# A change to a kernel

A Trainium2 kernel in Tile. Each change is traced through the code before it is run; then its result is given, and at the end why.

## The inputs

From the reference program:

~~~python
D_MODEL = 1024
BATCH = 1
SEQ = 256
DEPTH = 1
POOL_GROUPS = 4
POOL_WINDOWS = (2, 4, 8, 16)
POOL_GROUP_W = 128
POOL_W = POOL_GROUPS * POOL_GROUP_W
POOL_OUT_GROUP_W = D_MODEL // POOL_GROUPS
ATTN_HEADS = 16
HEAD_DIM = 64
ATTN_W = ATTN_HEADS * HEAD_DIM
Q_BLOCK = 128
N_BRANCH = 2
IN_W = POOL_W + 3 * ATTN_W + ATTN_HEADS + N_BRANCH * D_MODEL
PEER_HEADS = 8
N_KEYS = 128
N_EXPERTS = N_KEYS * N_KEYS
PEER_HALF = 128
PEER_KEY_DIM = 2 * PEER_HALF
PEER_TOPK = 16
TOK_CHUNK = 128
N_MOD = 6
EPS = 1e-6
NEG_INF = -1e30
DEPTH_2 = 2
N_A_LAYERS = DEPTH_2 // 2
N_B_LAYERS = DEPTH_2 - N_A_LAYERS
D_FF = 2816
RWKV_HEAD = 64
RWKV_HEADS = D_MODEL // RWKV_HEAD
LORA_DECAY = 64
LORA_AAA = 64
LORA_GATE = 160
RWKV_LN_EPS = 64e-5
N_SHIFT_MIX = 6
DIFF_HEAD = 64
DIFF_HEADS = D_MODEL // (2 * DIFF_HEAD)
DIFF_V_HEAD = 2 * DIFF_HEAD
NORM_EPS = 1e-6
SUBLN_EPS = 1e-5
_drawn_inputs = setup_inputs
def setup_inputs(seed=0):
    out = dict(first_inputs(seed))
    for name, value in second_inputs(seed + 1).items():
        if name != "x":
            out[name + "_2"] = value
    return out
def setup_inputs(seed=0):
    import zlib
    import numpy as np
    out = dict(_drawn_inputs(seed))
    spreads = {}
    factors = {'norm1_g': 3.675,
     'pool_scale': 4.824,
     'norm2_g': 8.656,
     'ffn_norm_2': 3.25,
     'mix_norm_2': 4.357,
     'rwkv_w1_2': 7.176,
     'rwkv_w2_2': 6.918,
     'rwkv_a0_2': 4.648,
     'rwkv_k_k_2': 64.0,
     'rwkv_k_a_2': 8.0,
     'rwkv_ln_g_2': 64.0,
     'rwkv_ln_b_2': 64.0,
     'kv_norm_2': 44.414,
     'k_norm_2': 52.389,
     'diff_q_norm_2': 64.0,
     'diff_subln_2': 64.0,
     'diff_lambda_2': 3.587}
    for name, (base, spread) in spreads.items():
        noise = np.random.default_rng([zlib.crc32(name.encode()), seed]).standard_normal(out[name].shape)
        drawn = base * np.exp(spread * noise) if base else spread * noise
        out[name] = __import__('jax').numpy.asarray(drawn.astype(out[name].dtype))
    for name, factor in factors.items():
        out[name] = (out[name] * factor).astype(out[name].dtype)
    return out
~~~

## The kernel

This version passes the check below. Parts that the changes do not touch are left out, as marked.

~~~python
import itertools
from contextlib import ExitStack
import numpy as np
import concourse.bass as bass
import concourse.tile as tile
from concourse import mybir
F32 = mybir.dt.float32
F32R = mybir.dt.float32r
BF16 = mybir.dt.bfloat16
F16 = mybir.dt.float16
U32 = mybir.dt.uint32
AF = mybir.ActivationFunctionType
ALU = mybir.AluOpType
AX = mybir.AxisListType
PSUM = bass.MemoryType.PSUM
T = 256
EO="l0 k1 k0 l1 r0 w0|K0 K1 R1 R0 P0 P1 P2 P3"
OS="iissiissisiissiisisisss"
RB={"i0": "C", "i1": "DE", "l0": "C", "l1": "DE", "c0": "C", "c1": "DE", "o": "AAB", "t": "AAB", "fv": "AAB", "fc": "C", "fg": "AAB", "f0": "C", "f1": "DE", "bo": "AAB", "p": "DE", "kq": "DE", "w": "C"}
OA="viiviviilitlitttiiicviLTcLcccTTccTccc"
OB="cocooocccfccfccOffcOOOFFppppFFqqrr"
KS=5
ASD=(0,2,4)
RAW = 5
BANK_BUFS = {"A": 2, "B": 1, "C": 3, "D": 1, "E": 1}
BANKS = {"g": "AAB", "s": "C", "n": "DE"}
PEER_BANKS = {"g": "A", "t": "BE", "s": "CCCD"}
D = 1024
NC = D // 128
NF = 2816
KF = NF // 128
def chained(*gens):
    for g in gens:
        yield from g
def weave(*gens):
    live = list(gens)
    while live:
        live = [g for g in live if next(g, live) is not live]
class Builder:
    def __init__(self, tc, ctx, a):
        self.tc, self.nc, self.ctx, self.a = tc, tc.nc, ctx, a
        self.uid = 0
        self.turn, self.banks = {}, BANKS
        self.const = ctx.enter_context(tc.tile_pool(name="const", bufs=1))
        self.slabs = ctx.enter_context(tc.tile_pool(name="slabs", bufs=1))
        self.ps = ctx.enter_context(tc.tile_pool(name="ps", bufs=1, space=PSUM))
        self.small = ctx.enter_context(tc.tile_pool(name="small", bufs=1))
        self.xs = ctx.enter_context(tc.tile_pool(name="xs", bufs=1))
        self.xpool = ctx.enter_context(tc.tile_pool(name="xres", bufs=1))
    def nm(self, s):
        self.uid += 1
        return f"{s}_{self.uid}"
    def bank(self, kind="g"):
        n = self.turn[kind] = self.turn.get(kind, -1) + 1
        tag = self.banks[kind][n % len(self.banks[kind])]
        return self.ps.tile([128, 512], F32, tag=tag, bufs=BANK_BUFS[tag], name=self.nm("bk" + tag))
# ... lines 57 to 61 left out
    def setup(self):
# ... lines 63 to 65 left out
        self.ident = self.load_const("ident")
        self.blk = self.load_const("blk")
        mask = self.load_const("mask")
        self.identb = self.const.tile([128, 128], BF16, name="identb")
        self.maskb = self.const.tile([128, 128], BF16, name="maskb")
        nc.vector.tensor_copy(self.identb, self.ident)
        nc.vector.tensor_copy(self.maskb, mask)
    def v(self, name, c):
        return self.vec[:, VEC[name], c:c + 1]
    def slab(self, src, n=1024, lo_eng=None):
# ... lines 76 to 80 left out
        nc.scalar.activation(hi[:, :n], raw[:, :n], AF.Copy)
        (lo_eng or nc.vector).tensor_tensor(lo[:, :n], raw[:, :n], hi[:, :n], op=ALU.subtract)
        return hi, lo
    def forget_slab(self):
# ... lines 85 to 91 left out
        nc.scalar.activation(v(hi), r, AF.Copy)
        nc.gpsimd.tensor_tensor(v(lo), r, v(hi), op=ALU.subtract)
        return hi, lo
    def mm3(self, out, slab, k0, kn, m, xh, xl, first, last, fresh=False):
        nc = self.nc
        hi, lo = slab
        h = hi[:, :kn * m].rearrange("p (k m) -> p k m", k=kn)
        l = lo[:, :kn * m].rearrange("p (k m) -> p k m", k=kn)
        order = [(w, x, i) for i in range(kn) for w, x in ((h, xh), (h, xl))] + [(l, xh, i) for i in range(kn)]
        if fresh:
            order = [(w, x, i) for w, x in ((h, xh), (l, xh), (h, xl)) for i in range(kn)]
        for n, (w, x, i) in enumerate(order):
            nc.tensor.matmul(out, w[:, i], x[k0 + i], start=first and n == 0, stop=last and n == 3 * kn - 1)
    def split(self, hi, lo, src):
        self.nc.scalar.activation(hi, src, AF.Copy)
        self.nc.vector.tensor_tensor(lo, src, hi, op=ALU.subtract)
    def lnexp(self, after):
        with self.tc.issue_after(after.ins):
# ... lines 110 to 115 left out
    def rsqrt(self, v, s):
# ... lines 117 to 119 left out
        for _ in range(2):
# ... lines 121 to 132 left out
    def progressive(self, pool, x, after):
        nc, ps, sq = self.nc, self.bank("s"), []
        self.lnexp(after)
        def squares(j):
            sq.append(pool.tile([128, 2, T], F32, tag="sqp", bufs=2, name=self.nm("sq")))
# ... lines 138 to 144 left out
    def sumsq_acc(self, pool, x, gname=None):
        nc, n = self.nc, 2 if gname else 1
        acc = []
        for c in range(NC):
# ... lines 149 to 154 left out
            else:
                acc.append(t)
# ... lines 157 to 164 left out
    def xsplit(self, x, gname, pool=None):
        nc = self.nc
        hs, ls = self.xtiles(pool)
        for c, (h, l) in enumerate(zip(hs, ls)):
            g = self.v(gname, c) if isinstance(gname, str) else gname[:, c:c + 1]
            nc.scalar.activation(h, x[:, c], AF.Copy, scale=g)
            nc.vector.scalar_tensor_tensor(l, x[:, c], g, h, op0=ALU.mult, op1=ALU.subtract)
        return hs, ls
    def ffn(self, x, i, final=None, shared=None, sums=False):
        nc, tc = self.nc, self.tc
        with tc.tile_pool(name=f"ffn{i}", bufs=1) as pool:
# ... lines 176 to 196 left out
            for j in range(KF // 2):
                banks = []
                for gu in range(2):
# ... lines 200 to 203 left out
                    banks.append(bk[:, :].rearrange("p (e t) -> p e t", e=2))
# ... lines 205 to 209 left out
                nc.vector.tensor_tensor(g, banks[0], rb, op=ALU.mult)
                last = nc.scalar.activation(g, g, AF.Silu)
                nc.vector.tensor_tensor(u, banks[1], rb, op=ALU.mult)
# ... lines 213 to 222 left out
            for mp in range(NC // 2):
                bk = self.bank("g")
                for e in range(2):
                    m = 2 * mp + e
                    o = bk[:, e * T:(e + 1) * T]
                    for k0 in range(0, KF, 8):
                        kn = min(8, KF - k0)
                        s = self.slab(w_out[m, :, k0:k0 + kn].rearrange("p k m -> p (k m)"), kn * 128)
                        self.mm3(o, s, k0, kn, 128, hh, hl, k0 == 0, k0 + kn == KF)
# ... lines 232 to 243 left out
    def mod_block(self, e, aside=False):
# ... lines 245 to 247 left out
        if aside:
            nc.gpsimd.tensor_tensor(raw, raw, self.cb, op=ALU.mult)
            nc.scalar.activation(raw, raw, AF.Copy, accum_out=self.mod[:, e:e + 1])
# ... lines 251 to 259 left out
    def modulated(self, pool, x, rstd, wsc, wsh):
        nc = self.nc
        hs, ls = self.xtiles()
        for c, (h, l) in enumerate(zip(hs, ls)):
# ... lines 264 to 271 left out
        bk = self.bank("g")
        for e in range(2):
            self.mm3(bk[:, e * T:(e + 1) * T], self.slab(src[b + e], lo_eng=lo_eng), 0, NC, 128, xh, xl, True, True)
        return bk[:, :].rearrange("p (e t) -> p e t", e=2)
    def tm_block(self, src, b, xh, xl):
        nc = self.nc
        bk = self.bank("g")
        for half in range(2):
            hi, lo = self.slab(src[b, half])
            h = hi[:, :].rearrange("p (k m) -> p k m", k=4)
            l = lo[:, :].rearrange("p (k m) -> p k m", k=4)
            for tt in range(2):
                o = bk[:, tt * 256:(tt + 1) * 256]
                for i in range(4):
                    k = half * 4 + i
                    xht, xlt = xh[k][:, tt * 128:(tt + 1) * 128], xl[k][:, tt * 128:(tt + 1) * 128]
                    nc.tensor.matmul(o, xht, h[:, i], start=k == 0 and tt == 0, stop=False)
                    nc.tensor.matmul(o, xlt, h[:, i], start=False, stop=False)
                    nc.tensor.matmul(o, xht, l[:, i], start=False, stop=k == 7 and tt == 1)
        return bk[:, :].rearrange("p (e t) -> p e t", e=2)
    def softmax_rows(self, pool, bk, n, w, rec_tag):
# ... lines 293 to 299 stand in the diff
        for i in range(n):
# ... lines 301 to 306 stand in the diff
        self.gain = self.small.tile([128, NC], F32, name="gain")
        with tc.tile_pool(name="front", bufs=1) as pool:
            self.cb = pool.tile([128, D], F32, name="cb")
            nc.scalar.dma_start(self.cb[:1], a["c"])
            self.ones2 = self.const.tile([128, T], F32, name="ones")
            self.ones = self.ones2[:, :128]
            nc.vector.memset(self.ones2, 1.0)
            for i in range(2):
                bk = self.bank("s")
                nc.tensor.matmul(bk, self.ones[:1], self.cb[:1, 512 * i:512 * i + 512], start=True, stop=True)
                nc.scalar.activation(self.cb[:, 512 * i:512 * i + 512], bk, AF.Copy)
            self.vec = self.load_const("vecs")
            x = self.new_x()
            for c in range(NC):
                nc.scalar.dma_start(x[:, c], a["xT"][:, c])
            self.setup()
            wpool = pool.tile([128, 4, 256], F32, name="wpool")
            icnt = pool.tile([128, 4, T], F32, name="icnt")
            fcon = pool.tile([128, 7 + 16], F32, name="fcon")
            rstd = self.rstd_from(pool, self.sumsq(pool, x), D, 1e-6)
            for c in range(NC):
# ... lines 328 to 345 left out
            def mod(n):
                for _ in range(n):
# ... lines 348 to 360 left out
            nc.vector.tensor_scalar(fz, f, fcon[:, 6:7], None, op0=ALU.add)
            nc.scalar.activation(fa, fz, AF.Abs)
            nc.scalar.activation(fa, fa, AF.Exp, scale=-1.0)
            fl = nc.scalar.activation(fa, fa, AF.Ln, bias=self.one_col)
            nc.vector.scalar_tensor_tensor(fa, fz, 0.0, fa, op0=ALU.min, op1=ALU.subtract)
            nc.vector.tensor_tensor_scan(F, self.ones2, fa, 0.0, op0=ALU.mult, op1=ALU.add)
            Fh = pool.tile([128, T], F32R, name="Fh")
            Fl = pool.tile([128, T], F32R, name="Fl")
            self.split(Fh, Fl, F)
            FA = pool.tile([128, T], F32R, name="FA")
            FB0 = pool.tile([128, T], F32, name="FB0")
            nc.vector.tensor_scalar(fz, Fh, fcon[:, 0:1], fcon[:, 2:3], op0=ALU.mult, op1=ALU.add)
            nc.vector.scalar_tensor_tensor(FA, Fl, fcon[:, 1:2], fz, op0=ALU.mult, op1=ALU.add)
            nc.vector.tensor_scalar(fa, Fh, fcon[:, 3:4], fcon[:, 5:6], op0=ALU.mult, op1=ALU.add)
            nc.vector.scalar_tensor_tensor(FB0, Fl, fcon[:, 4:5], fa, op0=ALU.mult, op1=ALU.add)
            with tc.issue_after(fl.ins):
                nc.scalar.dma_start(wpool, a["w_pool"])
                nc.scalar.dma_start(icnt, a["icnt"])
            for j in range(4):
                bk = pair(28, j)
                with tc.issue_after(fl.ins):
                    last = nc.scalar.activation(sgb[:, 2 * j:2 * j + 2], bk, AF.Sigmoid)
            pre = self.lnexp(last).ins
            y = [None] * NC
            def project(m):
                kk = pool.tile([128, 2, T], F32, tag="k", bufs=2, name=self.nm("k"))
                q = pool.tile([128, 2, T], F32, tag="q", bufs=2, name=self.nm("q"))
                v = pool.tile([128, 2, 256], F32, tag="v", bufs=2, name=self.nm("v"))
                nc.scalar.activation(kk, pair(12, m), AF.Copy)
                mod(1)
                nc.scalar.activation(q, pair(4, m), AF.Copy, scale=0.125)
                mod(1)
                nc.scalar.activation(v, self.tm_block(a["w_v"], m, xh, xl), AF.Copy)
                mod(2)
                return kk, q, v
            def attend(m, kk, q, v):
                FB = pool.tile([128, 4, T], F32R, tag="FB", bufs=2, name=self.nm("FB"))
# ... lines 398 to 439 stand in the diff
                y[2 * m], y[2 * m + 1] = t[:, 0], t[:, 1]
            kqv = project(0)
            for m in range(4):
                attend(m, *kqv)
                if m < 3:
                    kqv = project(m + 1)
            u = pool.tile([128, 4, T + 16], F32, name="u")
            u2 = pool.tile([128, 4, T + 16], F32, name="u2")
            pooled = pool.tile([128, 4, T], F32, name="pooled")
            nc.gpsimd.memset(u[:, :, :16], 0.0)
            nc.gpsimd.memset(u2[:, :, :16], 0.0)
            for j in range(2):
                bk = pair(0, j)
                nc.scalar.activation(u[:, 2 * j:2 * j + 2, 16:], bk, AF.Copy)
                nc.scalar.activation(pooled[:, 2 * j:2 * j + 2], bk, AF.Copy)
            src, dst = u, u2
            for s in range(4):
                d = 1 << s
                nc.vector.tensor_tensor(dst[:, s:, 16:], src[:, s:, 16:], src[:, s:, 16 - d:16 - d + T], op=ALU.add)
                t = pool.tile([128, T], F32, tag="pw", bufs=2, name=self.nm("pw"))
                nc.gpsimd.tensor_tensor(t, dst[:, s, 16:], icnt[:, s], op=ALU.mult)
                nc.gpsimd.tensor_tensor(pooled[:, s], t, pooled[:, s], op=ALU.subtract)
                src, dst = dst, src
            yh, yl = [], []
            for g in range(4):
                last = nc.scalar.activation(sga[:, 2 * g:2 * g + 2], pair(20, g), AF.Sigmoid)
                bk = self.bank("s")
                for e in range(2):
                    c = 2 * g + e
                    nc.tensor.matmul(bk[:, e * T:(e + 1) * T], wpool[:, g, e * 128:(e + 1) * 128], pooled[:, g],
                                     start=True, stop=True)
                    t = pool.tile([128, T], F32, tag="yt", bufs=3, name=self.nm("yt"))
                    nc.vector.scalar_tensor_tensor(t, bk[:, e * T:(e + 1) * T], self.v("pool_scale", c), sga[:, c],
                                                   op0=ALU.mult, op1=ALU.mult)
                    nc.vector.tensor_tensor(t, t, y[c], op=ALU.add)
                    h = pool.tile([128, T], F32R, tag=f"yh{c}", name=self.nm("yh"))
                    l = pool.tile([128, T], F32R, tag=f"yl{c}", name=self.nm("yl"))
                    self.split(h, l, t)
                    yh.append(h)
                    yl.append(l)
            mod(6 * NC)
            nc.vector.tensor_tensor(self.gain, self.vec[:, VEC["final_g"]], self.vec[:, VEC["ffn_norm0"]], op=ALU.mult)
            squares, total = self.progressive(pool, x, last)
            for j in range(4):
                if j:
                    bk = self.fm_pair(a["w_out"], 2 * j, yh, yl)
                else:
                    bk = self.bank("g")
                    slabs = [self.slab(a["w_out"][e]) for e in range(2)]
                    for k0, kn in ((0, KS), (KS, NC - KS)):
                        for e in range(2):
                            self.mm3(bk[:, e * T:(e + 1) * T], [t[:, k0 * 128:] for t in slabs[e]], k0, kn, 128, yh, yl,
# ... lines 492 to 502 left out
    def mm3_steps(self, out, slab, xh, xl, n=6):
# ... lines 504 to 506 left out
        for j, (w, x, i) in enumerate(order):
# ... lines 508 to 510 left out
    def peer(self, x, ss):
        nc, tc, a = self.nc, self.tc, self.a
        NI = 128
        HALF, QT = 64, 32
        TB = 16
        EXP_AT, SEL_AT = 13, 20
        self.banks, self.turn = PEER_BANKS, {}
        with tc.tile_pool(name="peer", bufs=1) as pool:
# ... lines 519 to 524 left out
            A = [None] * 4
            def quarter(q, p=pool, bufs=2):
                A[q] = p.tile([128, QT, T], F32, tag="A", bufs=bufs, name=self.nm("A"))
            def expert(n):
                o = 2 * n % QT
                return A[2 * n // QT][:, o:o + 2]
# ... lines 531 to 537 left out
            def u_run(lo, hi, lo_eng=None):
                for _ in chained(*(u_pair(n, lo_eng) for n in range(lo, hi))):
# ... lines 540 to 542 left out
            with tc.tile_pool(name="topk", bufs=1) as tp:
# ... lines 544 to 546 left out
                with tc.issue_after(self.modulate_end):
# ... lines 548 to 554 left out
                for j in range(8):
                    q = tp.tile([128, 2, T], F32, tag="q", bufs=2, name=self.nm("q"))
                    bk = self.fm_pair(a["w_query"], 2 * j, hh, hl, nc.gpsimd)
                    nc.scalar.activation(q, bk, AF.Copy)
# ... lines 559 to 564 left out
                    nc.scalar.activation(sc[:, :, 2 * j:2 * j + 2],
                                         b2[:, :].rearrange("p (t e n) -> p t e n", t=2, e=2), AF.Copy)
# ... lines 567 to 573 left out
                with tc.issue_after(self.modulate_end):
# ... lines 575 to 604 left out
                for r, p in ((0, af), (1, bf)):
                    o = tp.tile([128, 16, 16], F32, name=f"sel{r}")
                    for tt in range(2):
                        th = slice(8 * tt, 8 * tt + 8)
# ... lines 609 to 615 left out
                    sel.append(o)
                u_run(0, EXP_AT, nc.gpsimd)
                with tc.issue_after(u_pair.act.ins):
# ... lines 619 to 624 left out
                for src, dst, sc_ in ((sel[0], i1T, 1.0), (sel[1], i2T, 1.0), (ge, gT, 32768.0)):
                    bk = self.bank("s")
                    with tc.issue_after(u_pair.mm.ins):
                        for tt in range(2):
                            nc.tensor.transpose(bk[:, tt * 128:(tt + 1) * 128],
                                                src[:, 8 * tt:8 * tt + 8].rearrange("p h j -> p (h j)"), self.ident)
# ... lines 631 to 635 left out
            with tc.tile_pool(name="gate", bufs=1) as gpool:
                def gate(r):
                    for tb in range(T // TB):
                        ts = slice(tb * TB, (tb + 1) * TB)
                        hs = slice(tb * TB // 2, (tb + 1) * TB // 2)
# ... lines 641 to 651 left out
                        for h in range(0, TB, 8):
# ... lines 653 to 660 left out
                            for q in range(2):
                                w = A[2 * r + q][:, :, tb * TB + h:tb * TB + h + 8]
                                g = bk[:, :].rearrange("p (t i) -> p i t", t=8)[:, QT * q:QT * q + QT]
                                nc.vector.scalar_tensor_tensor(w, g, 1.0 / 32768.0, w, op0=ALU.mult, op1=ALU.mult)
                def v_pair(n):
# ... lines 666 to 682 left out
                    else:
                        for e in range(2):
                            for p, t in enumerate(terms(e)):
# ... lines 686 to 692 left out
                acc = [self.bank("s") for _ in range(4)]
                for _ in chained(*(v_pair(n) for n in range(q))):
# ... lines 695 to 698 left out
                for _ in chained(*(v_pair(n) for n in range(2 * q, 4 * q))):
# ... lines 700 to 705 left out
        self.banks, self.turn = BANKS, {}
# ... lines 707 to 726 left out
    def rwkv(self, x, ss):
        nc, tc, a = self.nc, self.tc, self.a
        self.banks = {**BANKS, **RB}
        LC = float(np.exp(-0.5))
        with tc.tile_pool(name="rwkv", bufs=1) as pool:
# ... lines 732 to 754 left out
            def mix(i, slots, first=False):
                hh, ll = (fmv(b8(s, F32R)) for s in slots)
                hs, ls = [], []
                for c in range(NC):
# ... lines 759 to 765 left out
                    if first:
                        nc.vector.scalar_tensor_tensor(H[:, c], x[:, c], self.v("mix_norm0", c), rstd,
                                                       op0=ALU.mult, op1=ALU.mult)
                        nc.scalar.activation(t, H[:, c], AF.Copy, scale=nmu[:, c:c + 1])
# ... lines 770 to 772 left out
                    nc.scalar.activation(hh[:, c], t, AF.Copy)
                    nc.gpsimd.tensor_tensor(ll[:, c], t, hh[:, c], op=ALU.subtract)
                    hs.append(hh[:, c])
                    ls.append(ll[:, c])
# ... lines 777 to 790 left out
            for g in range(4):
                cs = slice(2 * g, 2 * g + 2)
# ... lines 793 to 797 left out
            def kpair(j):
                bk = self.fm_pair(a["rk_k"], 2 * j, *xk)
                nc.scalar.activation(k[:, 2 * j:2 * j + 2], bk, AF.Copy)
# ... lines 801 to 803 left out
            def la():
                st["ta"] = lora1(a["rk_a1"], 64, mix(4, (9, 10)), AF.Copy, "ta")
            def w2a2():
                tw, ta = st["tw"], st["ta"]
                w2, a2 = wide(a["rk_w2"], 64), wide(a["rk_a2"], 64)
                for c in range(NC):
                    bk = self.bank("w")
                    cs = slice(c * 128, (c + 1) * 128)
# ... lines 812 to 815 left out
                pre = self.lnexp(last).ins
                st["pre"] = pre
# ... lines 818 to 823 left out
            pre, xr = st["pre"], st["xr"]
# ... lines 825 to 828 left out
            def keys(g):
                cs = slice(2 * g, 2 * g + 2)
                L, kk, sq, rv, rs = (t2(n) for n in ("acegi", "bdfhj", "fghij")[min(g, 2)])
                P, kr, ic = sw[:, cs], k[:, cs], sa[:, cs]
# ... lines 833 to 837 left out
                with tc.issue_after(pre):
                    for e in range(2):
                        nc.scalar.activation(kk[:, e], kr[:, e], AF.Copy, scale=self.v("rk_kk", 2 * g + e))
                    for e in range(2):
                        nc.vector.tensor_tensor_scan(L[:, e], rmask, P[:, e], 0.0, op0=ALU.mult, op1=ALU.add)
                        nc.gpsimd.tensor_scalar(t_[:, e], chunks(ic[:, e]), -1.0, self.v("rk_ka", 2 * g + e),
                                                op0=ALU.add, op1=ALU.mult)
                    self.rsq_block(kk, 0.0, 1.0, sq, rv, rs, mx=1e-24, kind="kq")
                    nc.vector.tensor_tensor(a_, ch(L[:, :]), ch(P), op=ALU.subtract)
                    nc.scalar.activation(P, L, AF.Exp, scale=-LC)
                    nc.scalar.activation(L, L, AF.Exp, scale=LC)
                    nc.scalar.activation(a_, a_, AF.Exp, scale=-LC)
                nc.gpsimd.tensor_copy(PC[:, cs], ch(P)[:, :, :, 63])
                nc.vector.tensor_tensor(kk, kk, rs, op=ALU.mult)
                nc.vector.scalar_tensor_tensor(a_, ch(kk[:, :]), -1.0, a_, op0=ALU.mult, op1=ALU.mult)
                nc.gpsimd.tensor_tensor(kk, kk, ic, op=ALU.mult)
                nc.vector.scalar_tensor_tensor(ch(kr), t_, 1.0, ch(kr), op0=ALU.add, op1=ALU.mult)
                for e in range(2):
                    for par in range(2):
                        ci = chunks(L[:, e])[:, par::2]
                        nc.vector.tensor_tensor(bk[:, e, par::2, 1 - par], chunks(kk[:, e])[:, par::2], ci, op=ALU.mult)
                        nc.gpsimd.tensor_tensor(bk[:, e, par::2, par], chunks(kr[:, e])[:, par::2], ci, op=ALU.mult)
            brow = [slice(32 * b, 32 * b + 32) for b in range(4)]
            flat = lambda t: t[:, :, :].rearrange("p h t -> p (h t)")
            def products(c):
                for e in range(2):
                    pr = slice(64 * e, 64 * e + 64)
                    bk = self.bank("p")
                    b5 = bk[:, :].rearrange("p (k a t) -> p k a t", k=4, a=2)
                    for ch in range(4):
                        nc.tensor.matmul(b5[:, ch].rearrange("p a t -> p (a t)"),
                                         BK[c][pr, ch].rearrange("p a t -> p (a t)"),
                                         AR[c][pr, ch].rearrange("p a t -> p (a t)"), start=True, stop=True)
# ... lines 871 to 873 left out
            def inverse(n):
# ... lines 875 to 894 left out
                for l in range(1, 5):
# ... lines 896 to 898 left out
                    nc.scalar.activation(T1, b1, AF.Copy)
# ... lines 900 to 905 left out
                for b in (0, 2):
# ... lines 907 to 911 left out
                    nc.scalar.activation(T2[brow[b + 1]], b1[brow[b + 1]], AF.Copy)
                yield
                for b in (0, 2):
# ... lines 915 to 919 left out
                    hs = slice(h0, h0 + 8)
                    nc.scalar.activation(X[brow[b], :, hs, 32:64], v4(b2[brow[b]]), AF.Copy)
# ... lines 922 to 924 left out
            def queries(j, xs):
# ... lines 926 to 936 left out
                nc.scalar.activation(bon[:, 2 * j:2 * j + 2], bb[:, :].rearrange("p (e t) -> p e t", e=2), AF.Copy)
            UVp, UV = [], []
            def values(j, xs):
                bk = self.tm_block(a["rk_v"], j, *xs)
                for par in range(2):
                    pr = slice(64 * par, 64 * par + 64)
                    nc.scalar.activation(UVp[par][pr, :, 4 * j:4 * j + 4],
                                         bk[pr].rearrange("p e (h i) -> p e h i", h=4), AF.Copy)
                yield
            PM = [None, None]
            def pm_tiles(A):
                PM[A] = [b8(s)[:, :].rearrange("p (k h t) -> p k h t", k=4, h=8) for s in ((13, 14), (5, 6))[A]]
            late = {}
            def gate_lora():
# ... lines 951 to 956 left out
                late["pre"] = self.lnexp(nc.scalar.activation(late["tgb"], bk[:32, :T], AF.Sigmoid)).ins
# ... lines 958 to 977 left out
            acts.update({"K": keys, "R": lambda j: queries(j, xr), "P": products})
# ... lines 979 to 982 left out
            for o in "is":
                for _ in env[o]:
                    pass
            def lookups(A):
                for cp in range(2):
                    bk = self.bank(("l0", "l1")[A])[:, :].rearrange("p (i q t) -> p i q t", q=2, i=4)
                    for par in range(2):
                        ch = 2 * cp + par
                        kr, br = slice(64 * par, 64 * par + 64), slice(64 * (1 - par), 128 - 64 * par)
                        for i in range(4):
                            for q in range(2):
                                h = 8 * A + 2 * i + q
                                nc.tensor.matmul(bk[br, i, q], PM[A][0][kr, ch, 2 * i + q], UV[ch][kr, h], start=True,
                                                 stop=True, tile_position=(64 * par, 64 * (1 - par)))
                        nc.scalar.activation(UV[ch][br, 8 * A:8 * A + 8], bk[br].rearrange("p i q t -> p (i q) t"),
                                             AF.Copy)
                    yield
            BT = [None, None]
            def transposed(A):
                BT[A] = b8((2, 12)[A])[:, :].rearrange("p (k c n) -> p k c n", k=4, c=4)
                for c in range(4 * A, 4 * A + 4):
                    t = t2(("ab", "hi")[A][c % 2], (4, 128))
# ... lines 1005 to 1007 left out
                    for ch in range(4):
                        nc.tensor.transpose(bk[:, ch * 128:(ch + 1) * 128], t[:, ch], self.ident)
                    nc.scalar.activation(BT[A][:, :, c % 4], bk[:, :].rearrange("p (k n) -> p k n", k=4), AF.Copy)
                    yield
            states = [[], []]
            def chain(A):
                S, kind = None, ("c0", "c1")[A]
                hp0 = 4 * A
                hold = [t[:, 4 * i:4 * i + 4] for t in (t2(n, (8, 64)) for n in ("cd", "fg")[A]) for i in range(2)]
                for ch in range(4):
                    par, cp = ch % 2, ch // 2
                    br = slice(64 * (1 - par), 128 - 64 * par)
                    u = UV[ch][br, 8 * A:8 * A + 8].rearrange("p (i q) t -> p i q t", q=2)
                    states[A].append(S)
                    if S is not None:
                        for q in range(2):
                            er = slice(64 * q, 64 * q + 64)
                            bk = self.bank(kind)[:, :T].rearrange("p (i t) -> p i t", i=4)
                            for i in range(4):
                                nc.tensor.matmul(bk[br, i], AR[hp0 + i][er, ch, 0], S[er, i], start=True, stop=True,
# ... lines 1028 to 1035 left out
                    nc.scalar.activation(u, bk[br], AF.Copy)
                    yield
                    if ch < 3:
                        bs = self.bank(kind)[:, :T].rearrange("p (i t) -> p i t", i=4)
                        for i in range(4):
                            for e in range(2):
                                nc.tensor.matmul(bs[64 * e:64 * e + 64, i], BT[A][:, ch, i, 64 * e:64 * e + 64],
                                                 UV[ch][:, 2 * (hp0 + i) + e], start=True, stop=True)
                        Sn, Sd = hold[ch], hold[3]
                        if S is None:
                            nc.vector.tensor_copy(Sn, bs)
                        else:
                            nc.gpsimd.tensor_tensor(Sd, S, PC[:, hp0:hp0 + 4, ch:ch + 1].to_broadcast([128, 4, 64]),
                                                    op=ALU.mult)
                            nc.vector.tensor_tensor(Sn, bs, Sd, op=ALU.add)
                        S = Sn
                        yield
            def outputs(A):
                hp0 = 4 * A
                for ch in range(4):
                    par, cp, S = ch % 2, ch // 2, states[A][ch]
                    by = self.bank("o")[:, :T].rearrange("p (i t) -> p i t", i=4)
                    ie = [(i, e, slice(64 * e, 64 * e + 64)) for i in range(4) for e in range(2)]
                    for i, e, er in ie:
                        nc.tensor.matmul(by[er, i], UV[ch][:, 2 * (hp0 + i) + e], PM[A][1][:, ch, 2 * i + e],
                                         start=i == 0, stop=S is None and i == 3)
                    for i, e, er in ie if S is not None else ():
                        nc.tensor.matmul(by[er, i], S[er, i], AR[hp0 + i][er, ch, 1], start=False, stop=i == 3)
                    nc.scalar.activation(Y[:, hp0:hp0 + 4, 64 * ch:64 * ch + 64], by, AF.Copy)
# ... lines 1065 to 1067 left out
            run = lambda g: [None for _ in g]
# ... lines 1069 to 1076 left out
            def finish(j):
                A = j // 2
                if j % 2 == 0:
                    tails[:] = [t[:, 1024 * k:1024 * k + 1024].rearrange("p (c t) -> p c t", c=4)
                                for t in [b8(i) for i in ((2, 13, 11), (5, 12, 14))[A]] for k in range(2)]
                    if A == 0:
# ... lines 1083 to 1085 left out
                        for i, t in enumerate(late["g2b"]):
                            nc.sync.dma_start(t, a["rk_g2"][128:, 512 * i:512 * i + 512])
                g2, g2b, tg, tgb = late["g2"], late["g2b"][A], late["tg"], late["tgb"]
                vb, yc, sq, v, s = (t[:, 2 * (j % 2):2 * (j % 2) + 2] for t in tails[:5])
                for par in range(2):
                    pr = slice(64 * par, 64 * par + 64)
                    bv = self.bank("fv")[:, :T].rearrange("p (e k t) -> p e k t", e=2, k=2)
                    for e in range(2):
                        for t in range(2):
                            h = 4 * j + 2 * e
                            nc.tensor.transpose(bv[:, e, t], UVp[par][pr, t, h:h + 2].rearrange("p h i -> p (h i)"),
                                                self.ident[pr, pr])
                    nc.scalar.activation(vb.rearrange("p e (k t) -> p e k t", k=4)[:, :, par::2], bv, AF.Copy)
                cs = slice(2 * j, 2 * j + 2)
# ... lines 1100 to 1106 left out
                for e in range(2):
                    fs = slice((2 * j + e) * 128, (2 * j + e + 1) * 128)
# ... lines 1109 to 1111 left out
                rs = self.rsq_block(bk, 64e-5, 64.0, sq, v, s, kind=("f0", "f1")[A])
# ... lines 1113 to 1117 left out
                for e in range(2):
                    c = 2 * j + e
                    self.split(yhh[:, c], yll[:, c], yc[:, e])
                    yh.append(yhh[:, c])
                    yl.append(yll[:, c])
                yield
            part = lambda i: self.out_part(x, a["rk_o"], i, yh, yl)
            p0 = part(0)
            env = {"c": chain(1), "o": outputs(0), "f": chained(finish(0), finish(1)), "p": p0, "O": outputs(1),
# ... lines 1127 to 1131 left out
        self.banks = BANKS
        return x
    def out_part(self, x, w, part, yh, yl, lo_eng=None):
        nc = self.nc
        k0, kn = ((0, 4), (4, 2), (6, 2))[part]
        n = 128 * kn
        m = 0
        for i in ((0, 1, 2, 3), (4, 5), (6, 7))[part]:
            hi, lo = self.slab(w[i], lo_eng=lo_eng)
            for o in range(0, 1024, 2 * n):
                bk = self.bank("g")
                for e in range(2):
                    es = slice(o + n * e, o + n * e + n)
                    self.mm3(bk[:, e * T:(e + 1) * T], (hi[:, es], lo[:, es]), k0, kn, 128, yh, yl, True, True)
# ... lines 1146 to 1155 left out
    def diff(self, x, kvh, kvl, kvr):
        nc, tc, a = self.nc, self.tc, self.a
        lam_init = 0.8 - 0.6 * float(np.exp(-0.3))
        with tc.tile_pool(name="diff", bufs=1) as pool:
            qn, kn = (pool.tile([128, NC, T], F32, name=n) for n in ("qn", "kn"))
# ... lines 1161 to 1167 left out
            for tt in range(2):
                nc.tensor.transpose(bk[:, tt * 128:(tt + 1) * 128], kvr[:, tt * 128:(tt + 1) * 128], self.ident)
            nc.vector.tensor_copy(rcol, bk[:, 0:T:128])
            def keys(m):
                self.norm_heads(pool, kn[:, 2 * m:2 * m + 2], self.fm_pair(a["w_k"], 2 * m, kvh, kvl), kvr,
                                self.v("heads_g", 0))
            def values(m):
                bk = self.tm_block(a["w_vs"], m, kvh, kvl)
                for tt in range(2):
                    nc.scalar.activation(v[:, tt, 256 * m:256 * m + 256], bk[:, tt], AF.Copy, scale=rcol[:, tt:tt + 1])
            def queries(m):
                self.norm_heads(pool, qn[:, 2 * m:2 * m + 2], self.fm_pair(a["w_q"], 2 * m, xh, xl), rstd, cols[:, 0:1])
            xh, xl = self.xsplit(x, "mix_norm1")
            keys(0)
            values(0)
            rstd = self.rstd_from(pool, self.sumsq_acc(pool, x)[:, 0], D, 1e-6)
            cols = pool.tile([128, 2], F32, name="cols")
            nc.vector.tensor_scalar(cols[:, 0:1], self.v("heads_g", 1), 0.125, None, op0=ALU.mult)
            nc.vector.tensor_scalar(cols[:, 1:2], self.v("heads_g", 2), 1.0 - lam_init, None, op0=ALU.mult)
            ls = pool.tile([128, 2], F32, name="ls")
            nl = pool.tile([128, 1], F32, name="nl")
            nc.vector.tensor_tensor(lam[:, 0:4:2], lam[:, 0:4:2], lam[:, 1:4:2], op=ALU.mult)
            nc.vector.tensor_reduce(ls, lam[:, 0:4:2], axis=AX.X, op=ALU.add)
            nc.scalar.activation(ls, ls, AF.Exp)
            nc.vector.tensor_tensor(nl, ls[:, 1:2], ls[:, 0:1], op=ALU.subtract)
            nc.vector.tensor_scalar(nl, nl, -lam_init, None, op0=ALU.add)
            abb = pool.tile([128, 384], BF16, name="abb")
            nc.vector.tensor_copy(abb, ab)
            ids = pool.tile([128, 8, 128], BF16, name="ids")
            for h in range(8):
# ... lines 1198 to 1216 stand in the diff
                for c in range(2):
                    h = 2 * m + c
                    tb = self.bank("n")
                    for i, P in ((0, P0), (1, P1)):
                        p, q = P[0][0][:, c], P[1][0][:, c]
                        nc.vector.tensor_scalar(p, p, P[0][1][:, c:c + 1], None, op0=ALU.mult)
                        nc.vector.scalar_tensor_tensor(p, q, P[1][1][:, c:c + 1], p, op0=ALU.mult, op1=ALU.add)
                        for s in range(i + 1):
                            o = 128 * i if s == 0 else 256
                            nc.tensor.transpose(tb[:, o:o + 128], p[:, 128 * s:128 * s + 128], self.ident)
                    pt = pool.tile([128, 384], F32, tag="pt", bufs=3, name=self.nm("pt"))
                    if c % 2:
                        nc.vector.tensor_copy(pt, tb[:, :384])
                    else:
                        nc.scalar.activation(pt, tb[:, :384], AF.Copy)
                    o = yb[:, c * T:(c + 1) * T]
                    vs = slice(128 * h, 128 * h + 128)
                    nc.tensor.matmul(o, v[:, 0, vs], pt[:, :256], start=True, stop=False)
                    nc.tensor.matmul(o[:, 128:], v[:, 1, vs], pt[:, 256:], start=False, stop=True)
                o = yb[:, :].rearrange("p (c t) -> p c t", c=2)
                sq, w, rs = (pool.tile([128, 2, T], F32, tag="nh" + n, bufs=2, name=self.nm("on")) for n in "qvs")
                nc.scalar.activation(sq, o, AF.Square)
                bk = self.bank("n")[:, :].rearrange("p (c t) -> p c t", c=2)
                for c in range(2):
                    nc.tensor.matmul(bk[:, c], self.ones, sq[:, c], start=True, stop=True)
                nc.vector.tensor_scalar(w, bk, -0.5 / 128, -0.5e-5, op0=ALU.mult, op1=ALU.add)
                self.rsqrt(w, rs)
                nc.vector.scalar_tensor_tensor(rs, o, cols[:, 1:2], rs, op0=ALU.mult, op1=ALU.mult)
                h = pool.tile([128, 2, T], F32R, tag=f"yh{m}", name=self.nm("yh"))
                l = pool.tile([128, 2, T], F32R, tag=f"yl{m}", name=self.nm("yl"))
                self.split(h, l, rs)
                for c in range(2):
                    yh.append(h[:, c])
                    yl.append(l[:, c])
            keys(1)
            queries(0)
            queries(1)
            for m in range(4):
                attend(m)
                if m < 3:
                    values(m + 1)
                if m < 2:
                    keys(m + 2)
                    queries(m + 2)
            for i in range(3):
                for _ in self.out_part(x, a["w_do"], i, yh, yl, nc.gpsimd if i == 2 else None):
                    pass
        return x
def trainium_blocks(tc, a, out):
    with ExitStack() as ctx:
        b = Builder(tc, ctx, a)
        x, ss = b.front()
        b.peer(x, ss)
        b.rwkv(x, b.ffn(x, 0, final="final_g", sums=True))
        b.ffn(x, 1)
        with tc.tile_pool(name="shared", bufs=1) as shared:
            kv = b.ffn(x, 2, shared=shared)
            b.diff(x, *kv)
        b.ffn(x, 3)
        for c in range(NC):
            tc.nc.sync.dma_start(out[:, c], x[:, c])
VECN = (["norm1_g", "norm2_g", "final_g", "pool_scale", "mix_norm0", "mix_norm1", "kv_norm"]
        + [f"mu{i}" for i in range(6)] + ["rk_w0", "rk_a0", "rk_kk", "rk_ka", "rk_rk", "rk_lng", "rk_lnb"]
        + ["heads_g"] + [f"ffn_norm{i}" for i in range(4)] + [f"b_mod{i}" for i in range(6)])
VEC = {n: i for i, n in enumerate(VECN)}
def fm(w):
    k, m = w.shape
    return w.reshape(k // 128, 128, m // 128, 128).transpose(2, 1, 0, 3)
# ... lines 1285 to 1295 left out
def constants():
    g = {}
    g["ident"] = np.eye(128, dtype=np.float32)
# ... lines 1299 to 1307 left out
    for m in (1, 2, 4, 8, 16):
        same = b[:, None] // (2 * m) == b[None] // (2 * m)
        lm.append(same & (b[:, None] % (2 * m) < m) & (b[None] % (2 * m) >= m))
    lm.append(b[:, None] == b[None])
# ... lines 1312 to 1326 left out
def layout(inp):
# ... lines 1328 to 1354 left out
    for n, s in (("w0", "w0"), ("a0", "a0"), ("kk", "k_k"), ("ka", "k_a"), ("lng", "ln_g"), ("lnb", "ln_b")):
        vecs["rk_" + n] = f(f"rwkv_{s}_2")[0]
    vecs["rk_rk"] = f("rwkv_r_k_2")[0].reshape(D)
    for i, n in enumerate("rk"):
# ... lines 1359 to 1390 left out
~~~

## The check

Each version is built for the chip and then run in the instruction-level simulator with its race detector on. The run must end, and the outputs must be finite and agree with the reference within bounds. A version can fail by a data race, a semaphore race, a deadlock, NaN or inf, wrong values, a read of memory that it has not written, or a refusal by the build. The simulator fills memory that was never written with NaN and refuses most reads of bytes that still belong to an earlier tile. Tile gives a tile its slot at its first write; tiles of one tag take their slots in the order in which the code first writes them, while other ready work may be reordered; a deadlock over slots is found when the kernel is built. The race detector takes semaphore waits and drains, with what follows from them, as order. Queue order serves between TensorE's matmuls and transposes, except in the row-tile case below; on another engine it does not order a compute instruction's write after an earlier compute instruction's read, whatever the distance. It also counts as data races, when nothing orders them, two engines on one PSUM bank and 32-partition quadrant, reads included; two matmuls from different row tiles of one tiling mode into one bank and quadrant; and two Pool instructions in which different Q7 cores both read or both write the same 16 partitions, the cores being counted from each operand's start partition. A wait on an engine's compute instruction covers its earlier compute instructions. Most reads of SBUF or PSUM bytes last written under another tensor's name are refused, padding included.

## Change 1, to the kernel above

~~~diff
--- before.py
+++ after.py
@@ -293,7 +293,7 @@
         nc = self.nc
         mx = pool.tile([128, 4], F32, tag="mx", bufs=4, name=self.nm("mx"))
         sm = pool.tile([128, 4], F32, tag="sm", bufs=4, name=self.nm("sm"))
-        P = pool.tile([128, 2 * w], F32, tag="P" + rec_tag, bufs=2, name=self.nm("P"))
+        P = pool.tile([128, n * w], F32, tag="P" + rec_tag, bufs=2, name=self.nm("P"))
         Pv = P[:, :].rearrange("p (n w) -> p n w", n=n)
         nc.vector.tensor_reduce(mx[:, :n], bk, axis=AX.X, op=ALU.max)
         nc.vector.tensor_scalar(mx[:, :n], mx[:, :n], -1.0, None, op0=ALU.mult)
@@ -301,6 +301,14 @@
             nc.scalar.activation(Pv[:, i], bk[:, i], AF.Exp, bias=mx[:, i:i + 1], accum_out=sm[:, i:i + 1])
         nc.vector.reciprocal(sm[:, :n], sm[:, :n])
         return Pv, sm
+    def scores(self):
+        S0 = self.bank("s")[:, :].rearrange("p (e c w) -> p e c w", e=2, c=2)
+        S1 = [self.bank("s")[:, :].rearrange("p (c w) -> p c w", c=2) for _ in range(2)]
+        regions = []
+        for e in range(2):
+            for c in range(2):
+                regions += [(e, c, 0, S0[:, e, c], e == c == 0), (1 - e, c, 1, S1[1 - e][:, c], c == 0)]
+        return S0.rearrange("p e c w -> p (e c) w"), S1, regions
     def front(self):
         nc, tc, a = self.nc, self.tc, self.a
         self.mod = self.small.tile([128, 6 * NC], F32, name="mod")
@@ -398,42 +406,44 @@
                 for j in range(4):
                     h = 4 * m + j
                     nc.vector.tensor_scalar(FB[:, j], FB0, fcon[:, 7 + h:8 + h], None, op0=ALU.mult)
-                P0, P1 = [], []
-                for e in range(2):
-                    p0 = 64 * e
-                    S0 = self.bank("s")[:, :T].rearrange("p (n w) -> p n w", n=2)
-                    S1 = self.bank("s")[:, :].rearrange("p (n w) -> p n w", n=2)
-                    for c in range(2):
-                        for i, o in ((0, S0[:, c]), (1, S1[:, c])):
-                            w = 128 * (i + 1)
-                            qs = slice(128 * i, 128 * i + 128)
-                            pr = slice(p0, p0 + 64)
-                            nc.tensor.matmul(o, q[pr, c, qs], kk[pr, c, :w], start=True, stop=False)
-                            nc.tensor.matmul(o, FA[pr, qs], FB[pr, 2 * c + e, :w], start=False, stop=False)
-                            nc.tensor.matmul(o[:, 128 * i:w], self.identb, self.maskb, start=False, stop=True)
-                    with tc.issue_after(pre):
-                        P0.append(self.softmax_rows(pool, S0, 2, 128, "a"))
-                        P1.append(self.softmax_rows(pool, S1, 2, 256, "b"))
+                S0, S1, regions = self.scores()
+                rows = [slice(64 * e, 64 * e + 64) for e in range(2)]
+                for e, c, i, o, first in regions:
+                    nc.tensor.matmul(o, q[rows[e], c, 128 * i:128 * i + 128], kk[rows[e], c, :128 * i + 128],
+                                     start=first, stop=False)
+                for e, c, i, o, first in regions:
+                    nc.tensor.matmul(o, FA[rows[e], 128 * i:128 * i + 128], FB[rows[e], 2 * c + e, :128 * i + 128],
+                                     start=False, stop=False)
+                for e, c, i, o, first in regions:
+                    nc.tensor.matmul(o[:, 128 * i:], self.identb, self.maskb, start=False, stop=True)
+                with tc.issue_after(pre):
+                    P0, sm0 = self.softmax_rows(pool, S0, 4, 128, "a")
+                    P1 = [self.softmax_rows(pool, S, 2, 256, "b") for S in S1]
                 yb = self.bank("s")
-                for j in range(4):
-                    e, p0, c = j % 2, 64 * (j % 2), j // 2
-                    pa = P0[e][0][:, c]
-                    pb = P1[e][0][:, c]
-                    nc.vector.tensor_scalar(pa, pa, P0[e][1][:, c:c + 1], None, op0=ALU.mult)
-                    nc.vector.tensor_scalar(pb, pb, P1[e][1][:, c:c + 1], None, op0=ALU.mult)
-                    tb = self.bank("n")
-                    nc.tensor.transpose(tb[:, :128], pa, self.ident)
-                    nc.tensor.transpose(tb[:, 128:256], pb[:, :128], self.ident)
-                    nc.tensor.transpose(tb[:, 256:384], pb[:, 128:], self.ident)
-                    pt = pool.tile([128, 384], F32, tag="pt", bufs=3, name=self.nm("pt"))
-                    if j % 2:
-                        nc.vector.tensor_copy(pt, tb[:, :384])
-                    else:
-                        nc.scalar.activation(pt, tb[:, :384], AF.Copy)
-                    o = yb[p0:p0 + 64, c * T:(c + 1) * T]
-                    vh = slice(64 * j, 64 * j + 64)
-                    nc.tensor.matmul(o, v[:, 0, vh], pt[:, :256], start=True, stop=False)
-                    nc.tensor.matmul(o[:, 128:], v[:, 1, vh], pt[:, 256:], start=False, stop=True)
+                for c in range(2):
+                    pts = []
+                    for e in range(2):
+                        pa, (Pb, smb) = P0[:, 2 * e + c], P1[e]
+                        pb = Pb[:, c]
+                        nc.vector.tensor_scalar(pa, pa, sm0[:, 2 * e + c:2 * e + c + 1], None, op0=ALU.mult)
+                        nc.vector.tensor_scalar(pb, pb, smb[:, c:c + 1], None, op0=ALU.mult)
+                        tb = self.bank("n")
+                        nc.tensor.transpose(tb[:, :128], pa, self.ident)
+                        nc.tensor.transpose(tb[:, 128:256], pb[:, :128], self.ident)
+                        nc.tensor.transpose(tb[:, 256:384], pb[:, 128:], self.ident)
+                        pt = pool.tile([128, 384], F32, tag="pt", bufs=3, name=self.nm("pt"))
+                        if e:
+                            nc.vector.tensor_copy(pt, tb[:, :384])
+                        else:
+                            nc.scalar.activation(pt, tb[:, :384], AF.Copy)
+                        pts.append(pt)
+                    for e, pt in enumerate(pts):
+                        vh = slice(64 * (2 * c + e), 64 * (2 * c + e) + 64)
+                        nc.tensor.matmul(yb[rows[e], c * T:(c + 1) * T], v[:, 0, vh], pt[:, :256], start=True, stop=False)
+                    for e, pt in enumerate(pts):
+                        vh = slice(64 * (2 * c + e), 64 * (2 * c + e) + 64)
+                        nc.tensor.matmul(yb[rows[e], c * T + 128:(c + 1) * T], v[:, 1, vh], pt[:, 256:],
+                                         start=False, stop=True)
                 t = pool.tile([128, 2, T], F32, tag=f"yb{m}", name=self.nm("yb"))
                 nc.vector.tensor_tensor(t, yb[:, :].rearrange("p (e t) -> p e t", e=2), sgb[:, 2 * m:2 * m + 2],
                                         op=ALU.mult)
@@ -1198,19 +1208,16 @@
                 nc.gpsimd.tensor_scalar(ids[:, h], self.ident, 2.0 ** -(h + 1), None, op0=ALU.mult)
             yh, yl = [], []
             def attend(m):
-                P0, P1 = [], []
-                for e in range(2):
-                    pr = slice(64 * e, 64 * e + 64)
-                    S0 = self.bank("s")[:, :T].rearrange("p (n w) -> p n w", n=2)
-                    S1 = self.bank("s")[:, :].rearrange("p (n w) -> p n w", n=2)
-                    for c in range(2):
-                        h = 2 * m + c
-                        for i, o in ((0, S0[:, c]), (1, S1[:, c])):
-                            w = 128 * (i + 1)
-                            nc.tensor.matmul(o, qn[pr, h, 128 * i:128 * i + 128], kn[pr, h, :w], start=True, stop=False)
-                            nc.tensor.matmul(o, ids[:, h], abb[:, 128 * i:128 * i + w], start=False, stop=True)
-                    P0.append(self.softmax_rows(pool, S0, 2, 128, f"a{e}"))
-                    P1.append(self.softmax_rows(pool, S1, 2, 256, f"b{e}"))
+                S0, S1, regions = self.scores()
+                for e, c, i, o, first in regions:
+                    pr, h = slice(64 * e, 64 * e + 64), 2 * m + c
+                    nc.tensor.matmul(o, qn[pr, h, 128 * i:128 * i + 128], kn[pr, h, :128 * i + 128],
+                                     start=first, stop=False)
+                for e, c, i, o, first in regions:
+                    nc.tensor.matmul(o, ids[:, 2 * m + c], abb[:, 128 * i:256 * i + 128], start=False, stop=True)
+                Pv, sm = self.softmax_rows(pool, S0, 4, 128, "a")
+                P0 = [(Pv[:, 2 * e:2 * e + 2], sm[:, 2 * e:2 * e + 2]) for e in range(2)]
+                P1 = [self.softmax_rows(pool, S, 2, 256, f"b{e}") for e, S in enumerate(S1)]
                 yb = self.bank("s")
                 for P in (P0, P1):
                     nc.vector.tensor_scalar(P[1][1][:, :2], P[1][1][:, :2], nl, None, op0=ALU.mult)
~~~

### Trace

1. The diff, hunk by hunk.
- Hunk 1: `P` in `softmax_rows` goes from `2 * w` to `n * w` columns; tags "P"+rec_tag, bufs=2.
- Hunk 2: new `scores()`: three "s" banks (S0, S1[0], S1[1]; tag C, 3 slots) and a list `regions` with a `first` flag.
- Hunk 3: front `attend`: score matmuls in three passes over `regions`; one softmax with n=4 over S0, two over S1; the `yb` matmuls regrouped per `c`; tags Pa, Pb, mx, sm, pt.
- Hunk 4: diff `attend`: the same in two passes; tag "Pa" replaces Pa0/Pa1; `P0` is built from views of one tile.

2. Shapes. S0 is `[128,512]` as e=2, c=2, w=128, regrouped as (e c) = 4 rows of 128. With n=4, w=128, `P` is `[128,512]` and `Pv` `[128,4,128]`; `mx[:, :4]` and `sm[:, :4]` fit the 4 columns. With n=2, w=256, `P` stays 512. Front Pa grows from 1 KiB to 2 KiB per slot, 2 KiB over two slots. In diff, Pa0 and Pa1 (2 × 2 × 1 KiB) become Pa (2 × 2 KiB), the same 4 KiB. The pool totals cannot be formed from the printed lines.

3. `regions` by hand, as (e, c, i, output, first):
- 0: (0,0,0) S0 cols 0:128, True
- 1: (1,0,1) S1[1] cols 0:256, True
- 2: (0,1,0) S0 128:256, False
- 3: (1,1,1) S1[1] 256:512, False
- 4: (1,0,0) S0 256:384, False
- 5: (0,0,1) S1[0] 0:256, True
- 6: (1,1,0) S0 384:512, False
- 7: (0,1,1) S1[0] 256:512, True only if `c == 0`, so False

Entry 1's tuple is `(1 - e, c, 1, S1[1 - e][:, c], c == 0)`, so the unpacked `e` always matches the S1 index.

4. Do the accumulation flags hold? The Trainium skill, "PSUM — Partial Sum Buffer", states that a first matmul clears the written-bits of the whole bank over the quadrants it writes, and that groups sharing a bank may set the flag only on the first matmul issued there, with disjoint columns. Each bank gets exactly one `start=True`: entries 0, 1 and 5. Each is the earliest matmul in the code on its bank, with 128 output partitions (`q[rows[e], c, 128 cols]` as stationary), so all four quadrants are cleared. Entries 2, 4, 6, 3, 7 find clear bits and overwrite. Pass 2 (`FA`,`FB`) adds on the same columns. Pass 3 adds the mask on `o[:, 128 * i:]`, 128 columns for both i, matching `maskb`. The sums are the same as before.

5. Operand indices. Front: `FB[rows[e], 2 * c + e, ...]` equals the old index; head j = 2c+e gives `vh` as before. `P0[:, 2 * e + c]` matches the (e c) order of S0, and `sm0` uses the same column. Diff: `abb[:, 128 * i:256 * i + 128]` is 0:128 for i=0 and 128:384 for i=1, equal to the old `128*i : 128*i + w`. `P0[e]` is rows 2e, 2e+1, so `P[0][0][:, c]` is (e=0,c) and `P[1][0][:, c]` is (e=1,c). The retained `P[1][1][:, :2]` on the view `sm[:, 2:4]` scales the e=1 reciprocals. All of these are written by the softmax before use.

6. Do two row tiles now write one bank? The operands `q[rows[e]]`, `kk[rows[e]]` have 64 partitions starting at 0 or 64. The Trainium skill, "TensorE: Matmul & The Clock Gate", states that the tile's row comes from the start partition of the operands, so e=0 is row tile 0 and e=1 is row tile 64, both K=64, M=128: one tiling mode. In the old code each `e` took its own S0 and S1 banks, and the slot reuse went through the softmax readers. Now:
- S1[1] receives entries 1 and 3, both e=1.
- S1[0] receives entries 5 and 7, both e=0.
- S0 receives entries 0 and 2 from row tile 0, entries 4 and 6 from row tile 64, all on partitions 0 to 127.

So S0 is one bank written in every quadrant from two row tiles. The PSUM skill page states that different row tiles may not access one bank at the same time and that software must synchronise them; the check says queue order does not serve across row tiles and counts such a pair as a race.

7. What could order entry 2 before entry 4? The only instruction between them is entry 3, a row-tile-64 matmul into another bank, ordered by queue alone. Entry 4's inputs `q` and `kk` are written by `nc.scalar.activation` calls in `project`, before entry 0, so any wait on them cannot cover entry 2. Entries 2 and 4 write disjoint columns of one tile from one engine, and Tile gives two TensorE instructions queue order only. A wait for S1[0]'s slot sits at entry 5, after entry 4, and covers an earlier tile's accessors. No printed line waits on entry 2 or drains TensorE before entry 4. The interleaving keeps the pair from being adjacent, but distance is not among the orders that the detector accepts. The race stands at m=0 in the front. It repeats at pass 2: entry 6 of pass 1 (row 64) against entry 0 of pass 2 (`FA[rows[0]]`, row 0) on S0, and in diff at every m.

8. Slots of tag C. S0, S1[1], S1[0] take all three slots, first written in that order. Earlier C tiles have readers that do not depend on these scores. unused For m=1..3 the third score bank needs the previous `yb`, read by `tensor_tensor(t, yb...)`, placed earlier in the code. No cycle forms. Lines 348 to 360 (`mod`) are left out.

9. SBUF slots. Pb (bufs=2) holds two live tiles, as before. mx and sm (bufs=4) hold three per attend instead of four. pt (bufs=3): two live per c; the fourth tile waits for the first, whose last reader is the c=0 `v[:, 1, vh]` matmul, earlier in the code than the c=1 transposes. `tb` alternates D and E, each freed by its copy.

10. The `yb` matmuls. Per c: two `start=True` matmuls on partitions 0:64 and 64:128, then two accumulating ones on columns c·256+128 onward. Each start clears only its own two quadrants, so the e=1 start leaves the e=0 bits set. The c=1 starts come after the c=0 groups end, and data survives the clear. All have K=128 from partition 0, one row tile, so queue order serves.

11. Weighing. Shapes, indices, flags and slots close. The one fault is S0 written from row tiles 0 and 64 with only queue order between them, present on every schedule and first met at entry 4 of the front's first `attend`. A build refusal over the front's extra 2 KiB would come earlier but nothing printed points to it. The forecast is a PSUM bank conflict reported as a data race.

Verdict before the run: it fails with a data race (chance of passing: 14 in 100).

### Result

The version failed with a data race.

~~~text
PsumBankConflict: PSUM bank conflict (core 0): PE WRITE(bkC_104_769) and the earlier PE WRITE(bkC_104_769) both use PSUM bank 0, partitions 0-31, and nothing orders them: the earlier instruction is PE instruction #373 and engine PE is only synchronized with PE instructions through #322. PSUM collision: two Tensor Engine matmuls from different row tiles (stationary operands at SBUF partitions 0 and 64, tiling mode 64x128) write the same PSUM bank quadrant (partitions 0-127 and 0-127) without ordering. The PE array runs different row tiles of one tiling mode concurrently; on trn2 this is NRT error 1004 (PSUM_COLLISION) at 4 or more fp32 columns per matmul and silently wrong sums at 1-2 columns.
Prior Instruction I-774 :  PE Matmult out=[dt.float32@bkC_104_769_set+128:[[512, 128], [1, 128]]] in=[dt.float32@k_73_557_set+256:[[512, 64], [1, 128]], dt.float32@q_74_558_set+256:[[512, 64], [1, 128]]] start_tensor_calc=False stop_tensor_calc=False tile_size=(64, 128) tile_position=(0, 0) 
Current Instruction I-776 :  PE Matmult out=[dt.float32@bkC_104_769_set+256:[[512, 128], [1, 128]]] in=[dt.float32@k_73_557_set+32768:[[512, 64], [1, 128]], dt.float32@q_74_558_set+32768:[[512, 64], [1, 128]]] start_tensor_calc=False stop_tensor_calc=False tile_size=(64, 128) tile_position=(64, 0) 
~~~

## Trying a fix

Steps 6 and 7 found this fault: I-774 is entry 2 (position (0, 0), columns 128:256), I-776 entry 4 (position (64, 0), column 256 on) of S0, `bkC_104_769`. A repair must put a semaphore wait between the row tiles, in both `attend` functions.

~~~diff
--- before.py
+++ after.py
@@ -290,11 +290,12 @@
                     nc.tensor.matmul(o, xht, l[:, i], start=False, stop=k == 7 and tt == 1)
         return bk[:, :].rearrange("p (e t) -> p e t", e=2)
-    def softmax_rows(self, pool, bk, n, w, rec_tag):
-        nc = self.nc
-        mx = pool.tile([128, 4], F32, tag="mx", bufs=4, name=self.nm("mx"))
+    def softmax_rows(self, pool, bk, n, w, rec_tag, mx=None):
+        nc = self.nc
         sm = pool.tile([128, 4], F32, tag="sm", bufs=4, name=self.nm("sm"))
         P = pool.tile([128, n * w], F32, tag="P" + rec_tag, bufs=2, name=self.nm("P"))
         Pv = P[:, :].rearrange("p (n w) -> p n w", n=n)
-        nc.vector.tensor_reduce(mx[:, :n], bk, axis=AX.X, op=ALU.max)
+        if mx is None:
+            mx = pool.tile([128, 4], F32, tag="mx", bufs=4, name=self.nm("mx"))
+            nc.vector.tensor_reduce(mx[:, :n], bk, axis=AX.X, op=ALU.max)
         nc.vector.tensor_scalar(mx[:, :n], mx[:, :n], -1.0, None, op0=ALU.mult)
         for i in range(n):
@@ -409,14 +410,18 @@
                 S0, S1, regions = self.scores()
                 rows = [slice(64 * e, 64 * e + 64) for e in range(2)]
-                for e, c, i, o, first in regions:
-                    nc.tensor.matmul(o, q[rows[e], c, 128 * i:128 * i + 128], kk[rows[e], c, :128 * i + 128],
-                                     start=first, stop=False)
-                for e, c, i, o, first in regions:
-                    nc.tensor.matmul(o, FA[rows[e], 128 * i:128 * i + 128], FB[rows[e], 2 * c + e, :128 * i + 128],
-                                     start=False, stop=False)
-                for e, c, i, o, first in regions:
-                    nc.tensor.matmul(o[:, 128 * i:], self.identb, self.maskb, start=False, stop=True)
+                mx = pool.tile([128, 4], F32, tag="mx", bufs=4, name=self.nm("mx"))
+                for half, part in enumerate((regions[:4], regions[4:])):
+                    for e, c, i, o, first in part:
+                        nc.tensor.matmul(o, q[rows[e], c, 128 * i:128 * i + 128], kk[rows[e], c, :128 * i + 128],
+                                         start=first, stop=False)
+                    for e, c, i, o, first in part:
+                        nc.tensor.matmul(o, FA[rows[e], 128 * i:128 * i + 128], FB[rows[e], 2 * c + e, :128 * i + 128],
+                                         start=False, stop=False)
+                    for e, c, i, o, first in part:
+                        nc.tensor.matmul(o[:, 128 * i:], self.identb, self.maskb, start=False, stop=True)
+                    hs = slice(2 * half, 2 * half + 2)
+                    nc.vector.tensor_reduce(mx[:, hs], S0[:, hs], axis=AX.X, op=ALU.max)
                 with tc.issue_after(pre):
-                    P0, sm0 = self.softmax_rows(pool, S0, 4, 128, "a")
+                    P0, sm0 = self.softmax_rows(pool, S0, 4, 128, "a", mx)
                     P1 = [self.softmax_rows(pool, S, 2, 256, "b") for S in S1]
                 yb = self.bank("s")
@@ -1210,11 +1215,15 @@
             def attend(m):
                 S0, S1, regions = self.scores()
-                for e, c, i, o, first in regions:
-                    pr, h = slice(64 * e, 64 * e + 64), 2 * m + c
-                    nc.tensor.matmul(o, qn[pr, h, 128 * i:128 * i + 128], kn[pr, h, :128 * i + 128],
-                                     start=first, stop=False)
-                for e, c, i, o, first in regions:
-                    nc.tensor.matmul(o, ids[:, 2 * m + c], abb[:, 128 * i:256 * i + 128], start=False, stop=True)
-                Pv, sm = self.softmax_rows(pool, S0, 4, 128, "a")
+                mx = pool.tile([128, 4], F32, tag="mx", bufs=4, name=self.nm("mx"))
+                for half, part in enumerate((regions[:4], regions[4:])):
+                    for e, c, i, o, first in part:
+                        pr, h = slice(64 * e, 64 * e + 64), 2 * m + c
+                        nc.tensor.matmul(o, qn[pr, h, 128 * i:128 * i + 128], kn[pr, h, :128 * i + 128],
+                                         start=first, stop=False)
+                    for e, c, i, o, first in part:
+                        nc.tensor.matmul(o, ids[:, 2 * m + c], abb[:, 128 * i:256 * i + 128], start=False, stop=True)
+                    hs = slice(2 * half, 2 * half + 2)
+                    nc.vector.tensor_reduce(mx[:, hs], S0[:, hs], axis=AX.X, op=ALU.max)
+                Pv, sm = self.softmax_rows(pool, S0, 4, 128, "a", mx)
                 P0 = [(Pv[:, 2 * e:2 * e + 2], sm[:, 2 * e:2 * e + 2]) for e in range(2)]
                 P1 = [self.softmax_rows(pool, S, 2, 256, f"b{e}") for e, S in enumerate(S1)]
~~~

Each half of `regions` gives every bank one row tile. The first `tensor_reduce` waits for the row-0 writes of S0, and Tile makes the row-64 writes wait for that read of the same bank, which closes the chain. Start flags, three C slots and mx counts hold. The remaining risks are Tile seeing no dependency across disjoint columns, and a second fault hidden so far, such as another row-tile pair. Passing looks likely. Chance of passing: 80 in 100.

The patched version stopped with an error in the simulator.

~~~text
RuntimeError: I-783: start=False matmul into bkC_104_769 outside an open accumulation group in that PSUM bank (none started, already stopped, or the data belongs to another group): missing start=True?
~~~

### A second try, on top of the first

The row-tile race no longer shows; the patch got past I-776 and uncovered a group fault. I-783 is a `start=False` matmul into `bkC_104_769`, the bank of S0. With one number taken by the added `mx`, the entries count I-773 to I-776, `FA` I-777 to I-780 and the masks I-781 to I-784, so I-783 is likely entry 2's mask. Entry 0's mask, two earlier, has `stop=True` and closed the group that entry 2 shares. Change 1 set one start per bank but left a stop on every region; the `ids` matmuls in diff have the same slip. Each half must open a bank's group at c=0 and close it at c=1. Entry 4 then needs its own start, since S0's first group is closed before the maximum is read.

~~~diff
--- before.py
+++ after.py
@@ -309,5 +309,5 @@
         for e in range(2):
             for c in range(2):
-                regions += [(e, c, 0, S0[:, e, c], e == c == 0), (1 - e, c, 1, S1[1 - e][:, c], c == 0)]
+                regions += [(e, c, 0, S0[:, e, c], c == 0), (1 - e, c, 1, S1[1 - e][:, c], c == 0)]
         return S0.rearrange("p e c w -> p (e c) w"), S1, regions
     def front(self):
@@ -419,5 +419,5 @@
                                          start=False, stop=False)
                     for e, c, i, o, first in part:
-                        nc.tensor.matmul(o[:, 128 * i:], self.identb, self.maskb, start=False, stop=True)
+                        nc.tensor.matmul(o[:, 128 * i:], self.identb, self.maskb, start=False, stop=c == 1)
                     hs = slice(2 * half, 2 * half + 2)
                     nc.vector.tensor_reduce(mx[:, hs], S0[:, hs], axis=AX.X, op=ALU.max)
@@ -1222,5 +1222,5 @@
                                          start=first, stop=False)
                     for e, c, i, o, first in part:
-                        nc.tensor.matmul(o, ids[:, 2 * m + c], abb[:, 128 * i:256 * i + 128], start=False, stop=True)
+                        nc.tensor.matmul(o, ids[:, 2 * m + c], abb[:, 128 * i:256 * i + 128], start=False, stop=c == 1)
                     hs = slice(2 * half, 2 * half + 2)
                     nc.vector.tensor_reduce(mx[:, hs], S0[:, hs], axis=AX.X, op=ALU.max)
~~~

Every bank now has one start and one stop per half, the form that `tm_block` already uses over two column ranges. Entry 4's start clears written-bits only after the e=0 columns are complete, so their data stays. In the front, the two `yb` groups open at once, e=0 and e=1 of one `c`, lie in separate quadrants, as in `outputs`. The open risks are whether the wait through `tensor_reduce` reaches entry 4 and whether the simulator objects to a later read of the first group. Both look small. Chance of passing: 85 in 100.

The patched version passed the check.

The run confirms the wait through `tensor_reduce` and the group flags in both `attend` functions; the patched version was not run on a chip. It cures both faults. It gives up overlap between S0's halves, and in the order of the code entries 5 and 7 come after the wait. "A repair must put a semaphore wait" is too strong: separate banks also serve. The first try's claim that the start flags hold was false under the check: once the masks of the first half have closed S0's group, entry 4 needs its own start. "The patch got past I-776" is true of the number only: the first try put entry 4 after the masks of the first half, so its run stopped at I-783 before entry 4, and only the last run shows that the row-tile race is gone. "One stop per half" is true of S0; each S1 bank is written in one half.

## Why change 1 failed

The rule is in the Trainium skill, "PSUM — Partial Sum Buffer": different row tiles cannot access one bank at once, and software must order them. In the kernel before the change each `e` took its own `S0` and `S1` tiles, so a score bank passed to the other row tile only after its softmax readers.

The second fault came from the flags. In this kernel the simulator takes a `start=False` matmul only inside an open group of its bank, and `stop=True` closes that group. Before the change every region had its own start and its own stop, in sequence; the change shared the start and kept the stop on each region.

A chip is exposed to the first fault: the skill page reports error 1004 at 4 or more fp32 columns, and these write 128. Whether this pair overlaps in time on a chip was not run. The second is a rule of the check: the same page gives the stop flag no observable effect on hardware.

The trace in hindsight. Steps 6 and 7 decided it, down to the pair of entries. Step 3's reading of entry 7 holds: the flag is `c == 0`, and c=1 gives False. Step 4 followed the start flags only and passed over `stop=True` on each region, so step 11's "The one fault" missed a second, which the race had hidden. The runs settle the doubts of steps 2, 8 and 11: the build accepted the extra 2 KiB of Pa and found no slot cycle. The repeats named in step 7, at pass 2 and in `diff`, were not reached by the first run; the patched version removes them by splitting `regions` into halves, with a `tensor_reduce` of S0 between them, in both `attend` functions.

To carry over. When a change packs several matmul outputs into one PSUM bank, list the operands' start partition for each write. Writes of one tiling mode from different row tiles on shared quadrants need separate banks, a wait or an explicit drain; disjoint columns and an instruction in between do not order them. List the stop flags beside the start flags as well: under this check, for matmuls written like these, regions on the same quadrants of a bank that share a start must share the stop, on the last matmul of the group.
